# A change to a kernel

A Trainium2 kernel in raw Bass. Each change is traced through the code before it is run; then its result is given, and at the end why.

## The inputs

From the reference program:

~~~python
D_MODEL = 1024
BATCH = 1
SEQ = 512
DEPTH = 1
DEC_BATCH = 8
DEC_SEQ = 1
PAST_LEN = 2048
PAGE_SIZE = 128
EPS = 1e-6
POOL_WINDOWS = (2, 4, 8, 16)
N_POOL_GROUPS = len(POOL_WINDOWS)
D_POOL = D_MODEL
POOL_GROUP = D_POOL // N_POOL_GROUPS
POOL_HIST = max(POOL_WINDOWS) - 1
ATT_GROUPS = ((128, 1), (512, 4), (2048, 16))
N_ATT_GROUPS = len(ATT_GROUPS)
N_SLOTS = 8
HEAD_DIM = 64
N_HEADS = N_ATT_GROUPS * N_SLOTS
D_ATT = N_HEADS * HEAD_DIM
D_ATT_OUT = N_SLOTS * HEAD_DIM
D_FF = 2816
CONV_W = 3
D_IN = D_POOL + 3 * D_ATT + 2 * D_MODEL
IN_SPLITS = (D_POOL, D_POOL + D_ATT, D_POOL + 2 * D_ATT, D_POOL + 3 * D_ATT, D_POOL + 3 * D_ATT + D_MODEL)
kernel_name = 'hybrid_pool_dilated_attn_convffn_step'
_drawn_inputs = setup_inputs
def setup_inputs(seed: int = 0) -> dict:
    key = jax.random.key(seed)
    ks = jax.random.split(key, 28)
    f32 = jnp.float32
    def nrm(k, shape, s=1.0):
        return jax.random.normal(k, shape, f32) * s
    def gain(k):
        return 1.0 + nrm(k, (DEPTH, D_MODEL), 0.05)
    L = [min(win, PAST_LEN) for win, _ in ATT_GROUPS]
    return {
        'x_prompt': nrm(ks[0], (BATCH, SEQ, D_MODEL)),
        'x_sample': nrm(ks[1], (DEC_BATCH, DEC_SEQ, D_MODEL)),
        'c_prompt': nrm(ks[2], (BATCH, D_MODEL)),
        'c_sample': nrm(ks[3], (DEC_BATCH, D_MODEL)),
        'cache_k_w128': nrm(ks[4], (DEPTH, DEC_BATCH, L[0], N_SLOTS, HEAD_DIM)),
        'cache_v_w128': nrm(ks[5], (DEPTH, DEC_BATCH, L[0], N_SLOTS, HEAD_DIM)),
        'cache_k_w512': nrm(ks[6], (DEPTH, DEC_BATCH, L[1], N_SLOTS, HEAD_DIM)),
        'cache_v_w512': nrm(ks[7], (DEPTH, DEC_BATCH, L[1], N_SLOTS, HEAD_DIM)),
        'cache_k_w2048': nrm(ks[8], (DEPTH, DEC_BATCH, L[2], N_SLOTS, HEAD_DIM)),
        'cache_v_w2048': nrm(ks[9], (DEPTH, DEC_BATCH, L[2], N_SLOTS, HEAD_DIM)),
        'state_pool': nrm(ks[10], (DEPTH, DEC_BATCH, POOL_HIST, D_POOL)),
        'state_conv': nrm(ks[11], (DEPTH, DEC_BATCH, CONV_W - 1, 2 * D_FF)),
        'w_ada': nrm(ks[12], (DEPTH, D_MODEL, 6 * D_MODEL), 0.5 * D_MODEL ** -0.5),
        'b_ada': nrm(ks[13], (DEPTH, 6 * D_MODEL), 0.01),
        'g_pre_mix': gain(ks[14]),
        'g_post_mix': gain(ks[15]),
        'g_pre_ffn': gain(ks[16]),
        'g_post_ffn': gain(ks[17]),
        'w_in': nrm(ks[18], (DEPTH, D_MODEL, D_IN), D_MODEL ** -0.5),
        'w_pool_map': nrm(ks[19], (DEPTH, N_POOL_GROUPS, POOL_GROUP, POOL_GROUP), POOL_GROUP ** -0.5),
        'pool_scale': 1.0 + nrm(ks[20], (DEPTH, D_POOL), 0.1),
        'w_proj_pool': nrm(ks[21], (DEPTH, D_POOL, D_MODEL), D_POOL ** -0.5),
        'w_proj_att': nrm(ks[22], (DEPTH, D_ATT_OUT, D_MODEL), D_ATT_OUT ** -0.5),
        'w_out': nrm(ks[23], (DEPTH, D_MODEL, D_MODEL), D_MODEL ** -0.5),
        'w_up': nrm(ks[24], (DEPTH, D_MODEL, 2 * D_FF), D_MODEL ** -0.5),
        'w_conv': nrm(ks[25], (DEPTH, CONV_W, 2 * D_FF), CONV_W ** -0.5),
        'b_conv': nrm(ks[26], (DEPTH, 2 * D_FF), 0.01),
        'w_down': nrm(ks[27], (DEPTH, D_FF, D_MODEL), D_FF ** -0.5),
    }
def setup_inputs(seed=0):
    import zlib
    import numpy as np
    out = dict(_drawn_inputs(seed))
    spreads = {}
    factors = {'b_ada': 3.604, 'g_post_mix': 4.027, 'g_post_ffn': 4.133, 'b_conv': 8.0}
    for name, (base, spread) in spreads.items():
        noise = np.random.default_rng([zlib.crc32(name.encode()), seed]).standard_normal(out[name].shape)
        drawn = base * np.exp(spread * noise) if base else spread * noise
        out[name] = jnp.asarray(drawn.astype(out[name].dtype))
    for name, factor in factors.items():
        out[name] = (out[name] * factor).astype(out[name].dtype)
    return out
~~~

## The kernel

This version passes the check below. Parts that the changes do not touch are left out, as marked.

~~~python
from contextlib import ExitStack
import concourse.bass as bass
from concourse import mybir
F32 = mybir.dt.float32
F32R = mybir.dt.float32r
BF16 = mybir.dt.bfloat16
ALU = mybir.AluOpType
ACT = mybir.ActivationFunctionType
AX_X = mybir.AxisListType.X
P = 128
D = 1024
KT = D // P
TP = 512
NB = 8
TC = TP + NB
HALF = TC // 2
NS, HD = 8, 64
DA = NS * HD
DILS = (1, 4, 16)
NG = len(DILS)
# ... lines 21 to 25 left out
FT = FF // P
EPS = 1e-6
NEG = -1e30
BIG = 3e38
NADA = 6 * KT
MC = NB + 1
# ... lines 32 to 48 left out
SADA = 8
# ... lines 50 to 67 left out
def program(nc, ins, outs):
# ... lines 69 to 72 left out
    with ExitStack() as ctx:
        def sem(name):
            return ctx.enter_context(nc.semaphore(name))
# ... lines 76 to 78 left out
        def region(nbytes):
            at = top[0]
# ... lines 81 to 83 left out
        def put(name, shape, dt, at):
            return nc.alloc_sbuf_tensor_at(name, [P, *shape], dt, offset=at)
        def new(name, shape, dt=F32):
            n = 2 if dt == BF16 else 4
            for s in shape:
                n *= s
            return put(name, shape, dt, region(n))
        FULL = KT * TC * 4
        r_act = region(2 * FULL)
        act_hi, act_lo = put("act_hi", [KT, TC], F32R, r_act), put("act_lo", [KT, TC], F32R, r_act + FULL)
        ffn = put("ffn", [KT, TC], F32, r_act)
        r_x = region(FULL)
        xT = put("xT", [KT, TC], F32, r_x)
# ... lines 97 to 101 left out
        x_rows = put("x_rows", [4, D], F32, r_z)
        xs_rows = put("xs_rows", [D], F32, r_z + FULL)
        c_rows, c_tanh, c_silu = (put(n, [D], F32, r_z + FULL + 4096 * i) for i, n in ((1, "c_rows"), (2, "c_tanh"), (3, "c_silu")))
        r_u = region(FULL)
        uT = put("uT", [KT, TC], F32, r_u)
# ... lines 107 to 114 left out
        ada_rows = new("ada_rows", [2, 2, P])
        r_ada = region(4 * UW * 4)
        vec_rows = put("vec_rows", [3, P], F32, r_ada)
# ... lines 118 to 127 left out
        def ada_slot(s):
            return ada_raw[s if s < SADA else 2 if s == SADA else 8 + s % 2 if s < OADA else 10 + s % 2]
        r_s = top[0]
        S = new("S", [2, 2, 256])
        PT = new("PT", [2, 512])
# ... lines 133 to 138 stand in the diff
        mod = new("mod", [NADA, MC])
        siluT = new("siluT", [KT * MC + 32 - MC])
        fold4 = new("fold4", [MC])
        sel = new("sel", [NG * NB], F32R)
        own_head, own_sample = new("own_head", [NS]), new("own_sample", [NB])
        vec = new("vec", [3 * 88])
        a_m, a_f, gg_m, gg_f = (new(n, [KT, MC]) for n in ("a_m", "a_f", "gg_m", "gg_f"))
        ident, ones = new("ident", [P]), new("ones", [1])
        smpT = new("smpT", [PAIRS, 9, NB])
        u_tail = new("u_tail", [KT, TAIL])
# ... lines 149 to 155 stand in the diff
        picked, stat_t = new("picked", [16, 4]), new("stat_t", [4, 2, 2])
        gap, wgt, share = new("gap", [2, 2, 4]), new("wgt", [2, 2, 4]), new("share", [2, 2, 4])
        total, rtotal = new("total", [2, 4]), new("rtotal", [2, 4])
        small = new("small", [KT, NB])
        seed = new("seed", [14])
# ... lines 161 to 189 left out
        hu_rows = put("hu_rows", [CONV_TAIL, P], F32, r_cv)
        y_rows = put("y_rows", [4, D], F32, r_ff)
        ys_rows = put("ys_rows", [D], F32, r_ff + 16384)
        acc = [psum("acc0", [P, 2, 512]), psum("acc1", [P, 2, 512])]
# ... lines 194 to 206 stand in the diff
            return x.rearrange("p (r a i) -> p a i r", r=NR, a=2)
        def in_time(x):
            return x.rearrange("p a (i r) -> p a i r", r=NR)
        def blk(x, i):
# ... lines 211 to 213 left out
        raw_full = [sem(f"raw_full{i}") for i in range(RAW)]
        ada_in = [sem(f"ada_in{i}") for i in range(8)]
        kS_full = [sem(f"kS_full{i}") for i in range(4)]
        vS_full = sem("vS_full")
        ada_done, ada_rowed, folded, ada_out = sem("ada_done"), sem("ada_rowed"), sem("folded"), sem("ada_out")
        q_split, q_cast, q_out, pr_zeroed, pv_done = sem("q_split"), sem("q_cast"), sem("q_out"), sem("pr_zeroed"), sem("pv_done")
        masks_ready, o_rowed = sem("masks_ready"), sem("o_rowed")
# ... lines 221 to 228 stand in the diff
            sem(x) for x in ("c_tanhed", "c_ready", "silu_turned", "silu_out", "vec_turned", "vec_out"))
        xs_loaded = sem("xs_loaded")
        x_turned, x_out, xs_turned, xs_out, hist_turned, hist_ready = (
            sem(x) for x in ("x_turned", "x_out", "xs_turned", "xs_out", "hist_turned", "hist_ready"))
        squared, summed, mean_ready, std_ready, rooted, rs_ready = (
            sem(x) for x in ("squared", "summed", "mean_ready", "std_ready", "rooted", "rs_ready"))
        xr_ready, gained, us_ready = sem("xr_ready"), sem("gained"), sem("us_ready")
        u_ready, act_ready, act_split, x_upd = sem("u_ready"), sem("act_ready"), sem("act_split"), sem("x_upd")
        v_turned, k_turned, v_nat, k_nat = sem("v_turned"), sem("k_turned"), sem("v_nat"), sem("k_nat")
        v_out, k_out = [sem(f"v_out{g}") for g in range(NG)], [sem(f"k_out{i}") for i in range(2)]
        stepped, maxed, expd, turned, copied, o_taken = (
            sem(x) for x in ("stepped", "maxed", "expd", "turned", "copied", "o_taken"))
        stat_moved, gap_ready, wgt_ready, share_ready, share_spread, o_joined, o_hid, o_lod = (
            sem(x) for x in ("stat_moved", "gap_ready", "wgt_ready", "share_ready", "share_spread", "o_joined", "o_hid", "o_lod"))
        smpT_ready, rows_turned, smp_ready, smp_stored, smp_back, new_rows = (
            sem(x) for x in ("smpT_ready", "rows_turned", "smp_ready", "smp_stored", "smp_back", "new_rows"))
        tail_turned, tail_ready, tail_stored = sem("tail_turned"), sem("tail_ready"), sem("tail_stored")
        pooled_split, mixed_hid, merged, merged_split = sem("pooled_split"), sem("mixed_hid"), sem("merged"), sem("merged_split")
        prod_done, score_sum, smp_in, smp_max, smp_exp = sem("prod_done"), sem("score_sum"), sem("smp_in"), sem("smp_max"), sem("smp_exp")
        o_new_ready, smp_turned, pr_ready, smp_summed, os_hid, os_lod = (
            sem(x) for x in ("o_new_ready", "smp_turned", "pr_ready", "smp_summed", "os_hid", "os_lod"))
        conv_used, conv_turned, ssqd = sem("conv_used"), sem("conv_turned"), sem("ssqd")
        tap1, taps, hu_tailed, gelud, gated, g_hid, g_lod = (
            sem(x) for x in ("tap1", "taps", "hu_tailed", "gelud", "gated", "g_hid", "g_lod"))
        hu_turned, hu_rowed, y_turned, ys_turned, y_ready, ys_ready, y_out = (
            sem(x) for x in ("hu_turned", "hu_rowed", "y_turned", "ys_turned", "y_ready", "ys_ready", "y_out"))
        silu_zeroed, copy_done, rows_done = sem("silu_zeroed"), sem("copy_done"), sem("rows_done")
# ... lines 256 to 263 left out
        def _(sp):
# ... lines 265 to 271 left out
            def ada_load(s):
                if s == SADA:
                    sp.wait_ge(ada_done, 3)
                if s == SADA + 1:
                    sp.wait_ge(ada_done, SADA)
                if s >= SADA + 2:
                    sp.wait_ge(ada_done, s - 1)
                sp.dma_start(ada_slot(s)[:, :, :], block_of(w_ada, ADA[s] * 2 * P, 2 * P)).then_inc(ada_in[s % 8], 16)
# ... lines 280 to 293 left out
                sp.dma_start(rows_of(p, g, 1), vN[:, g, :, :] if g else vN[:, 0, 3, :]).then_inc(v_out[g], 16)
            def store_k(p, g):
                i = p * NG + g
                sp.wait_ge(k_nat, i + 1)
# ... lines 298 to 304 stand in the diff
            for i, n in enumerate(("g_pre_mix", "g_post_mix", "g_pre_ffn", "g_post_ffn", "pool_scale")):
                sp.dma_start(vec_rows[48 + 8 * i:56 + 8 * i, 0, :], rows(ins[n])).then_inc(vec_loaded, 16)
            wc = rows(ins["w_conv"][0])
            sp.dma_start(vec_rows[0:88, 1, :], wc[0:88, :]).then_inc(vec_loaded, 16)
            sp.dma_start(vec_rows[0:44, 2, :], wc[88:132, :]).then_inc(vec_loaded, 16)
            sp.dma_start(vec_rows[44:88, 2, :], rows(ins["b_conv"])).then_inc(vec_loaded, 16)
            def pair_unit(n):
                _, p, k = UNITS[n]
                if k < 9:
                    g, part = divmod(k, 3)
                    at = p * P + (D + part * NG * DA + g * DA)
                elif k < 11:
                    at = p * 2 * P + (k - 9) * P
                else:
                    at = p * 2 * P + (D + 3 * NG * DA + (k - 11) // 2 * D + (k - 11) % 2 * P)
# ... lines 320 to 326 left out
            sp.dma_start(hist_rows[0:NB * POOL_HIST, :], ins["state_pool"][0].rearrange("b t n -> (b t) n")).then_inc(hist_loaded, 16)
# ... lines 328 to 440 left out
                    unit(("down", m, part), tiles(w_down)[:, r0:r1, m * P:(m + 1) * P])
# ... lines 442 to 463 left out
        def _(pool):
# ... lines 465 to 485 left out
            def sum_tiles(base, first):
                for k in range(KT):
                    pool.wait_ge(squared, first + k + 1)
                    if k == 0:
                        pool.tensor_copy(ssq[:, :], sq[:, 0, :]).then_inc(ssqd, 1)
# ... lines 491 to 497 stand in the diff
                evacuated(pool, ("pair", gi, 10))
                t0 = 2 * gi
                step(pool.tensor_copy(u_tail[:, t0:t0 + 2, :], uT[:, t0:t0 + 2, TP - POOL_HIST:TC]))
                for t in (t0, t0 + 1):
                    u = uT[:, t, 0:TP]
                    step(pool.tensor_copy(pw[:, 0, 16:17], uT[:, t, 0:1]))
# ... lines 504 to 522 left out
            for i in range(6):
                pool.wait_ge(kS_full[i % 4], 16 * (i // 4 + 1))
                pool.wait_ge(q_out, 4 * i + 4)
                pool.tensor_tensor(kS[i][:, :, :], kS[i][:, :, :], qB[i % 2][:, :, :], ALU.mult).then_inc(prod_done, 1)
            pool.wait_ge(prod_done, 6)
            pool.memset(prT[:, :, :], 0.0).then_inc(pr_zeroed, 1)
# ... lines 529 to 535 stand in the diff
                    evacuated(pool, ("up", i, half))
                    pool.tensor_copy(hu_tail[:, i + half * FT:i + half * FT + 1, :], he[half][i % 2][:, 2 + TP - 2:2 + TC].unsqueeze(1)).then_inc(hu_tailed, 1)
        @block.scalar
        def _(act):
            def split(n):
                if n >= len(UNITS):
                    return
                act.wait_ge(raw_full[n % RAW], 16 * (n // RAW + 1))
                if n >= HL:
                    act.wait_ge(unit_done, n - HL + 1)
                act.activation(w_hi[:, n % HL, 0:unit_cols(n)], raw[:, n % RAW, 0:unit_cols(n)], ACT.Copy).then_inc(hi_ready, 1)
            def free(s):
                return acc_free[SUM[s] % 2]
            def of(s):
                return accv[SUM[s] % 2]
            act.wait_ge(c_loaded, 32)
            act.activation(c_tanh[0:MC, :], c_rows[0:MC, :], ACT.Tanh, scale=0.5).then_inc(c_tanhed, 1)
# ... lines 553 to 570 stand in the diff
            def modulate(u, a, shift0, before, us, k):
                act.wait_ge(xr_ready, before + k + 1)
                act.activation(u[:, k, 0:TP], u[:, k, 0:TP], ACT.Identity, bias=mod[:, shift0 + k, PROMPT:MC], scale=a[:, k, PROMPT:MC]).then_inc(u_ready, 1)
                act.wait_ge(u_ready, before + k + 1)
# ... lines 575 to 583 stand in the diff
                modulate(uT, a_m, 0, 0, k // 2 + 1, k)
            def step(p, j):
                if 1 <= j <= STEPS:
                    t = p * STEPS + j - 1
                    act.wait_ge(turned, t + 1)
# ... lines 589 to 591 left out
                    act.activation(dst, src, ACT.Copy).then_inc(copied, 1)
# ... lines 593 to 601 left out
            def joined(p):
                act.wait_ge(o_joined, p + 1)
                act.activation(o_hi[:, p, 0:TP], oU[:, 0, :], ACT.Copy).then_inc(o_hid, 1)
# ... lines 605 to 653 left out
            for pos, (what, m) in enumerate(MID):
# ... lines 655 to 662 left out
                if what == "map":
                    for q in range(4):
# ... lines 665 to 669 left out
                        act.activation(halves(mix_hi[:, i, :]), of(("map", i)), ACT.Identity, scale=vec[:, 80 + i:81 + i]).then_inc(mixed_hid, 1)
# ... lines 671 to 676 left out
                def merged_hi(i):
                    act.wait_ge(merged, i + 1)
                    act.activation(act_hi[:, i, :], tha[:, i, :], ACT.Copy).then_inc(act_ready, 1)
# ... lines 680 to 685 left out
                if (what, m) == ("map", 1):
                    act.wait_ge(tail_turned, 1)
                    act.wait_ge(q_cast, 4)
                    act.activation(tail_rows[0:TAIL, :], psT[0:TAIL, :], ACT.Copy).then_inc(tail_ready, 1)
                if (what, m) == ("pp", 7):
                    act.wait_ge(smp_summed, 1)
                    act.activation(o_hi[:, :, TP:TC], psT[:, 0:PAIRS * NB].rearrange("p (a b) -> p a b", a=PAIRS), ACT.Copy).then_inc(os_hid, 1)
            for m in range(8):
                s = ("out", m)
                done(act, ("out", m, 0))
# ... lines 696 to 708 stand in the diff
                modulate(norm_u, a_f, 24, KT, 5, k)
            act.activation(seed[:, 13:14], eps[:, :], ACT.Gelu_apprx_tanh)
            for i in range(FT):
                m = i % 2
# ... lines 713 to 728 left out
                act.activation(g_hi[:, i, :], gm[m][:, :], ACT.Copy).then_inc(g_hid, 1)
            for m in range(8):
                for part in range(3):
                    done(act, ("down", m, part))
                    split(N["down", m, part] + 2)
# ... lines 734 to 740 stand in the diff
                        act.wait_ge(hu_turned, i + 1)
                        act.activation(hu_rows[0:2 * FT, 5 * i:5 * i + 5, :].rearrange("p a b -> p (a b)"), t[0:2 * FT, 0:5 * P], ACT.Copy).then_inc(hu_rowed, 1)
            root(4)
            for k in range(KT):
                act.wait_ge(y_turned, k + 1)
                act.activation(y_rows[:, :, k * P:(k + 1) * P], psT[:, 512 * (k % 2):512 * (k % 2) + 512].rearrange("p (a b) -> p a b", a=4),
                               ACT.Copy).then_inc(y_ready, 1)
            act.wait_ge(ys_turned, 1)
            act.activation(ys_rows[0:NB, :], acc[0][0:NB, :, :].rearrange("p a b -> p (a b)"), ACT.Copy).then_inc(ys_ready, 1)
        @block.vector
        def _(dve):
            n = [0]
            def mark(ins_):
                n[0] += 1
                ins_.then_inc(dve_step, 1)
                return n[0]
            def mine():
                dve.wait_ge(dve_step, n[0])
            def split(n):
                if n >= len(UNITS):
                    return
                dve.wait_ge(hi_ready, n + 1)
                cols = unit_cols(n)
                if n >= HL:
                    dve.wait_ge(unit_done, n - HL + 1)
                dve.tensor_tensor(w_lo[:, n % HL, 0:cols], raw[:, n % RAW, 0:cols], w_hi[:, n % HL, 0:cols].bitcast(F32), ALU.subtract).then_inc(lo_ready, 1)
            def free(s):
                return acc_free[SUM[s] % 2]
            def of(s):
                return accv[SUM[s] % 2]
            def ada_evac(s):
# ... lines 772 to 782 stand in the diff
                return dve.scalar_tensor_tensor(dst[:, k0:k0 + nk, :], mod[:, scale0 + k0:scale0 + k0 + nk, :], plus, v, ALU.add, ALU.mult)
            dve.memset(siluT[:, KT * MC:], 0.0).then_inc(silu_zeroed, 1)
            dve.wait_ge(c_tanhed, 1)
            dve.scalar_tensor_tensor(c_silu[0:MC, :], c_tanh[0:MC, :], 1.0, c_rows[0:MC, :], ALU.add, ALU.mult).then_inc(c_ready, 1)
            dve.wait_ge(pool_k, 1)
            dve.tensor_reduce(fold4[:, :], ident[:, :].rearrange("p (j c) -> p c j", j=4)[:, 0:MC, :], AX_X, ALU.add)
# ... lines 789 to 791 left out
            dve.tensor_reduce(own_sample[bs, :], ident[bs, bs].rearrange("p (b h) -> p b h", h=NS), AX_X, ALU.add).then_inc(masks_ready, 1)
            mark(dve.tensor_reduce(ind4[:, 0, :], ident[:, :].rearrange("p (a b) -> p b a", b=4), AX_X, ALU.add))
            mine()
            mark(dve.tensor_scalar(ind4[:, 1, :], ind4[:, 0, :], -NEG, NEG, ALU.mult, ALU.add))
            mine()
            mark(dve.tensor_copy(near[:, :].rearrange("p (i r) -> p i r", r=NR), ident[:, :].unsqueeze(2).to_broadcast([P, P, NR])))
# ... lines 798 to 811 stand in the diff
                mark(dve.scalar_tensor_tensor(h, v, -0.5, r0, ALU.mult, ALU.mult))
                mine()
                mark(dve.tensor_tensor(nrm[:, 4, :], h, r0, ALU.mult))
                mine()
                dve.scalar_tensor_tensor(r1, nrm[:, 4, :], 1.5, r0, ALU.add, ALU.mult).then_inc(rooted, 1)
            def lo_of(u, k, base):
# ... lines 818 to 843 stand in the diff
                win = 2 ** (gi + 1)
                at = gi // 2 * 512 + gi % 2 * 240
                src = psT[:, at:at + 240].rearrange("p (k b t) -> p k b t", k=2, b=NB)[:, :, :, 16 - win:]
                ins_ = dve.tensor_reduce(hist_sum[:, 2 * gi:2 * gi + 2, :], src, AX_X, ALU.add)
# ... lines 848 to 974 left out
            for pos, (what, m) in enumerate(MID):
# ... lines 976 to 1015 left out
                if what == "pa":
                    for q in range(2):
# ... lines 1018 to 1025 left out
                        dve.scalar_tensor_tensor(v, v, 1.0, of(("pa", i)), ALU.add, ALU.mult).then_inc(free(("pa", i)), 1)
# ... lines 1027 to 1030 left out
            for j in range(2):
                src = psT[:, 512 * j:512 * j + NB * 2 * FT].rearrange("p (b m) -> p b m", b=NB)
                w = vec[:, 88 + 44 * j:132 + 44 * j].unsqueeze(1).to_broadcast([P, NB, 2 * FT])
                dve.tensor_tensor(cst[:, j, :].rearrange("p (b m) -> p b m", b=NB), src, w, ALU.mult).then_inc(conv_used, 1)
            dve.wait_ge(conv_used, 2)
            mark(dve.tensor_tensor(hsc[:, :, :].rearrange("p b m -> p (b m)"), cst[:, 0, :], cst[:, 1, :], ALU.add))
            mark(dve.memset(ssq[:, :], 0.0))
            mine()
            def add_square(s, base, m):
                evacuated(dve, s)
                if m:
                    dve.wait_ge(ssqd, base + m)
# ... lines 1043 to 1049 stand in the diff
                    modulation(OADA + m - 5)
            def post_norm(src, gg, roots):
                inverse_root(roots)
                dve.wait_ge(rs_ready, roots)
                mark(dve.tensor_tensor(small[:, :, :], src[:, :, TP:TC], rs_s(roots).unsqueeze(1).to_broadcast([P, KT, NB]), ALU.mult))
                mine()
# ... lines 1056 to 1058 left out
                for k in range(KT):
                    mark(dve.scalar_tensor_tensor(src[:, k, 0:TP], src[:, k, 0:TP], gg[:, k, PROMPT:MC], rs_p(roots), ALU.mult, ALU.mult))
                    mine()
                    dve.tensor_tensor(xT[:, k, 0:TP], xT[:, k, 0:TP], src[:, k, 0:TP], ALU.add).then_inc(x_upd, 1)
            modulation(OADA + 3)
            post_norm(mixT, gg_m, 2)
            dve.wait_ge(ada_out, OADA + 4)
# ... lines 1066 to 1075 left out
            for k in range(KT + 2):
                if k < KT:
                    dve.tensor_tensor(norm_u[:, k, 0:TP], xT[:, k, 0:TP], rs_p(3), ALU.mult).then_inc(xr_ready, 1)
# ... lines 1079 to 1082 left out
            for i in range(FT):
                m = i % 2
                for half in range(2):
# ... lines 1086 to 1091 left out
                    dve.scalar_tensor_tensor(c[:, 0:TP], h[:, 1:1 + TP], w1, c[:, 0:TP], ALU.mult, ALU.add).then_inc(tap1, 1)
                    dve.wait_ge(tap1, e + 1)
                    dve.scalar_tensor_tensor(c[:, 0:TP], h[:, 0:TP], w0, c[:, 0:TP], ALU.mult, ALU.add).then_inc(taps, 1)
                    split(N[s] + 2)
                dve.wait_ge(gelud, i + 1)
                dve.wait_ge(taps, 2 * i + 2)
                dve.tensor_tensor(gm[m][:, :], gm[m][:, :], cv[1][m][:, :], ALU.mult).then_inc(gated, 1)
                dve.wait_ge(g_hid, i + 1)
                dve.tensor_tensor(g_lo[:, i, :], gm[m][:, :], g_hi[:, i, :].bitcast(F32), ALU.subtract).then_inc(g_lod, 1)
# ... lines 1101 to 1107 stand in the diff
            def blocks(s, slot, pairs, hi, lo, first=True, last=True):
                b = SUM[s] % 2
                for i, (blk_, t) in enumerate(pairs):
                    wh, wl = w_hi[:, slot, blk_ * P:(blk_ + 1) * P], w_lo[:, slot, blk_ * P:(blk_ + 1) * P]
                    for j, (w, x) in enumerate(((wh, hi), (wh, lo), (wl, hi))):
                        for half in range(2):
                            ins_ = pe.matmul(acc[b][:, half, 0:HALF], w, x[:, t, half * HALF:(half + 1) * HALF],
                                             start=first and i == 0 and j == 0, stop=last and i == len(pairs) - 1 and j == 2)
                return ins_
            def ready(u):
                pe.wait_ge(lo_ready, N[u] + 1)
                return N[u] % HL
# ... lines 1120 to 1123 left out
            def first_bank_read():
                if put_in["scores"]:
                    pe.wait_ge(maxed, put_in["scores"])
                if put_in["adas"]:
                    pe.wait_ge(ada_rowed, put_in["adas"])
            def second_bank_read():
                if put_in["scores"]:
                    pe.wait_ge(maxed, put_in["scores"])
                if put_in["values"]:
                    pe.wait_ge(o_taken, put_in["values"])
                if put_in["folds"]:
                    pe.wait_ge(ada_out, put_in["folds"])
                if put_in["stats"]:
# ... lines 1137 to 1152 stand in the diff
            pe.wait_ge(c_ready, 1)
# ... lines 1154 to 1167 stand in the diff
                    ins_ = pe.matmul(psR[:, j:j + 1], ssq[:, at:at + P], ones[:, :], start=True, stop=True)
                ins_.then_inc(summed, 1)
            def spread(n):
                pe.wait_ge(rooted, n)
# ... lines 1172 to 1209 stand in the diff
                ins_ = pe.transpose(psT[:, at:at + NB * POOL_HIST], hist_rows[0:NB * POOL_HIST, k * P:(k + 1) * P],
                                    ident[0:NB * POOL_HIST, 0:NB * POOL_HIST])
            ins_.then_inc(hist_turned, 1)
            def step(p, j):
                t, i = p * STEPS + j, j - 2
                if j < STEPS:
# ... lines 1216 to 1223 left out
                    for c in range(1 if j < 4 else 2):
                        for h in range(2):
                            rows = slice(64 * h, 64 * h + 64)
                            at = 512 * h
# ... lines 1228 to 1279 left out
            def spread_shares(p):
# ... lines 1281 to 1284 left out
                for g in range(2):
                    for b in range(4):
                        for h in range(2):
                            at = 512 * g + b * P
# ... lines 1289 to 1354 left out
            def sample_values():
                pe.wait_ge(pr_ready, 1)
                for i in range(6):
                    g, h = divmod(i, 2)
                    pe.wait_ge(vS_full, 96)
                    for j in range(4):
                        b = 4 * h + j
                        at = (NB * NS - NS) + (NB * NS - NS) * b
# ... lines 1363 to 1371 left out
            for pos, (what, m) in enumerate(MID):
# ... lines 1373 to 1391 left out
                if what == "pp":
# ... lines 1393 to 1402 left out
                    blocks(("pp", m), slot, [(i, i) for i in range(KT // 2, KT)], mix_hi, mix_lo, first=False).then_inc(unit_done, 1)
# ... lines 1404 to 1407 left out
                if what == "pa":
                    if m == 0:
                        pe.wait_ge(os_lod, 1)
                    for q in range(2):
                        take(("pa", 2 * m + q))
                        ins_ = blocks(("pa", 2 * m + q), slot, [(2 * kt + q, kt) for kt in range(4)], o_hi, o_lo)
                        ins_.then_inc(unit_done if q else part_done, 1)
            pe.wait_ge(conv_loaded, 16)
            for j in range(2):
                for b in range(NB):
                    at = 512 * j + b * 2 * FT
                    ins_ = pe.transpose(psT[:, at:at + 2 * FT], conv_rows[0:2 * FT, 2 * b + j, :], ident[0:2 * FT, 0:2 * FT])
            ins_.then_inc(conv_turned, 1)
            for m in range(8):
                slot = ready(("out", m, 0))
                take(("out", m))
                if m == 0:
                    pe.wait_ge(merged_split, 8)
                blocks(("out", m), slot, [(i, i) for i in range(KT)], act_hi, act_lo).then_inc(unit_done, 1)
                if m >= 4:
# ... lines 1428 to 1439 stand in the diff
            for i in range(FT):
                for half in range(2):
                    s = ("up", i, half)
                    slot = ready(s)
                    take(s)
                    if i == 0 and half == 0:
                        for k in range(KT):
                            pe.wait_ge(act_split, 8 + k + 1)
# ... lines 1448 to 1450 left out
                    ins_.then_inc(unit_done, 1)
            for m in range(8):
                for part in range(3):
# ... lines 1454 to 1459 left out
                    t0 = 8 * part
                    blocks(("down", m), slot, [(i, t0 + i) for i in range(min(8, FT - t0))], g_hi, g_lo, first=part == 0, last=part == 2).then_inc(unit_done, 1)
                if m == 5:
                    pe.wait_ge(hu_tailed, 2 * FT)
                    for j in range(CONV_TAIL):
                        t, at = (psS, psT)[j // 5], j % 5 * P
# ... lines 1466 to 1472 stand in the diff
            for k in range(KT):
                pe.wait_ge(x_upd, KT + k + 1)
                if k >= 2:
                    pe.wait_ge(y_ready, k - 1)
                for t in range(4):
                    at = 512 * (k % 2) + t * P
# ... lines 1479 to 1483 left out
def kernel(**inputs):
# ... lines 1485 to 1488 left out
    arrays, ins = {}, {}
    for name, a in inputs.items():
        a = np.ascontiguousarray(a)
        arrays[f"in_{name}"] = a
        ins[name] = nc.dram_tensor(f"in_{name}", a.shape, mybir.dt.from_np(a.dtype), kind="ExternalInput").ap()
    names = []
    def out(name, *shape):
        names.append(f"out_{name}")
        return nc.dram_tensor(f"out_{name}", shape, F32, kind="ExternalOutput").ap()
# ... lines 1498 to 1505 left out
~~~

## The check

Each version is built for the chip and then run in the instruction-level simulator with its race detector on. The run must end, and the outputs must be finite and agree with the reference within bounds. A version can fail by a data race, a semaphore race, a deadlock, NaN or inf, wrong values, a read of memory that it has not written, or a refusal by the build. The simulator fills memory that was never written with NaN and refuses most reads of bytes that still belong to an earlier tile.

## Change 1, to the kernel above

~~~diff
--- before.py
+++ after.py
@@ -133,6 +133,7 @@
         oU = new("oU", [2, TP])
         mask = new("mask", [4, P], BF16)
         region(1600)
+        x_sq = put("x_sq", [2, D], F32, r_s)
         sq, ssq = put("sq", [2, TC], F32, r_s), put("ssq", [TC], F32, r_s + 2 * TC * 4)
         r_pw = region(2 * (16 + TP) * 4)
         pw = put("pw", [2, 16 + TP], F32, r_pw)
@@ -149,7 +150,7 @@
         hist_sum = new("hist_sum", [KT, NB])
         inv_count = new("inv_count", [16])
         eps = new("eps", [1])
-        nrm = new("nrm", [6, 5])
+        nrm, x_sum = new("nrm", [6, 5]), new("x_sum", [5])
         ind4 = new("ind4", [2, 4])
         near = new("near", [TP])
         stat = new("stat", [2, 2, 2, 4])
@@ -194,13 +195,14 @@
         psS = psum("psS", [P, 1024])
         psT = psum("psT", [P, 1024])
         psA, psO, psM, psE = psS[:, 256:512], psS[:, 768:896], psS[:, 896:896 + 2 * MC], psS[:, 928:992]
+        psA_first, psM_first = [psA, psS[:, 512:768]], [psS[:, 896 + 2 * MC * i:896 + 2 * MC * (i + 1)] for i in range(2)]
         psR = acc[1][:, 0, 400:405]
         accv = [a[:, :, 0:HALF] for a in acc]
         roots = {1: psT, 2: psS, 3: psS, 4: psS}
         def rs_p(n):
             return roots[n][:, 0:TP]
         def rs_s(n):
-            return roots[n][:, TP + P - NB:TP + P]
+            return roots[n][:, TP:TP + NB] if n == 1 else roots[n][:, TP + P - NB:TP + P]
         def halves(x):
             return x.rearrange("p (a b) -> p a b", a=2)
         def by_class(x):
@@ -221,8 +223,9 @@
         hi_ready, lo_ready = sem("hi_ready"), sem("lo_ready")
         unit_done, part_done = sem("unit_done"), sem("part_done")
         acc_free = [sem("acc_free0"), sem("acc_free1")]
-        c_loaded, vec_loaded, x_loaded, hist_loaded, conv_loaded = (
-            sem(x) for x in ("c_loaded", "vec_loaded", "x_loaded", "hist_loaded", "conv_loaded"))
+        c_loaded, vec_loaded, hist_loaded, conv_loaded = (
+            sem(x) for x in ("c_loaded", "vec_loaded", "hist_loaded", "conv_loaded"))
+        x_loaded, x_summed = [sem(f"x_loaded{t}") for t in range(4)], sem("x_summed")
         pool_k, pool_step, pooled = sem("pool_constants"), sem("pool_step"), sem("pooled")
         dve_step = sem("dve_step")
         c_tanhed, c_ready, silu_turned, silu_out, vec_turned, vec_out = (
@@ -298,7 +301,8 @@
                 sp.dma_start(rows_of(p, g, 0), kN[:, i % 2, :, :] if g else kN[:, i % 2, 0, :]).then_inc(k_out[i % 2], 16)
             sp.dma_start(c_rows[0:NB, :], ins["c_sample"]).then_inc(c_loaded, 16)
             sp.dma_start(c_rows[NB:MC, :], ins["c_prompt"]).then_inc(c_loaded, 16)
-            sp.dma_start(x_rows[:, :, :], ins["x_prompt"][0].rearrange("(t p) n -> p t n", p=P)).then_inc(x_loaded, 16)
+            for t in range(4):
+                sp.dma_start(x_rows[:, t, :], ins["x_prompt"][0, t * P:(t + 1) * P]).then_inc(x_loaded[t], 16)
             sp.dma_start(xs_rows[0:NB, :], ins["x_sample"].rearrange("b t n -> (b t) n")).then_inc(xs_loaded, 16)
             rows = lambda x: x.rearrange("a (m c) -> (a m) c", c=P)
             sp.dma_start(vec_rows[0:48, 0, :], rows(ins["b_ada"])).then_inc(vec_loaded, 16)
@@ -491,7 +495,6 @@
                     else:
                         pool.wait_ge(ssqd, base + k)
                         pool.tensor_tensor(ssq[:, :], ssq[:, :], sq[:, k % 2, :], ALU.add).then_inc(ssqd, 1)
-            sum_tiles(0, 0)
             for gi in range(4):
                 win = 2 ** (gi + 1)
                 evacuated(pool, ("pair", gi, 9))
@@ -529,7 +532,7 @@
             for i in range(8):
                 evacuated(pool, ("pa", i))
                 pool.tensor_tensor(tha[:, i, :], tha[:, i, :], thp[:, i, :], ALU.add).then_inc(merged, 1)
-            sum_tiles(16, KT)
+            sum_tiles(8, 0)
             pool.wait_ge(tail_stored, 32)
             for i in range(FT):
                 for half in range(2):
@@ -553,18 +556,14 @@
             act.wait_ge(silu_turned, 1)
             act.activation(siluT[:, 0:KT * MC].rearrange("p (k c) -> p k c", k=KT), acc[1][:, 0, 0:KT * MC].rearrange("p (k c) -> p k c", k=KT),
                            ACT.Copy, scale=0.5).then_inc(silu_out, 1)
+            for i in range(8):
+                t, k0 = i // 2, i % 2 * 4
+                act.wait_ge(x_turned, i + 1)
+                act.activation(xT[:, k0:k0 + 4, t * P:(t + 1) * P], psT[:, 512 * (i % 2):512 * (i % 2) + 512].rearrange("p (a b) -> p a b", a=4), ACT.Copy).then_inc(x_out, 1)
             act.wait_ge(xs_turned, 1)
             act.activation(xT[:, :, TP:TC], acc[0][:, 1, 256:256 + KT * NB].rearrange("p (a b) -> p a b", a=KT), ACT.Copy).then_inc(xs_out, 1)
             act.wait_ge(vec_turned, 1)
             act.activation(vec[:, :], acc[1][:, 1, 0:3 * 88], ACT.Copy).then_inc(vec_out, 1)
-            act.wait_ge(xs_out, 1)
-            for k in range(KT):
-                act.wait_ge(x_turned, k + 1)
-                act.activation(xT[:, k, 0:TP], psT[:, 512 * (k % 2):512 * (k % 2) + 512], ACT.Copy).then_inc(x_out, 1)
-                act.wait_ge(x_out, k + 1)
-                if k >= 2:
-                    act.wait_ge(ssqd, k - 1)
-                act.activation(sq[:, k % 2, :], xT[:, k, :], ACT.Square).then_inc(squared, 1)
             def root(n):
                 act.wait_ge(mean_ready, n)
                 act.activation(nrm[:, 1, :], nrm[:, 0, :], ACT.Sqrt).then_inc(std_ready, 1)
@@ -575,9 +574,9 @@
                 act.wait_ge(us_ready, us)
                 act.activation(act_hi[:, k, :], u[:, k, :], ACT.Copy).then_inc(act_ready, 1)
             root(1)
-            act.activation(seed[:, 12:13], eps[:, :], ACT.Tanh)
             split(0)
             split(1)
+            act.activation(seed[:, 12:13], eps[:, :], ACT.Tanh)
             for k in range(KT):
                 if k % 2 == 0:
                     act.wait_ge(gained, k // 2 + 1)
@@ -696,13 +695,13 @@
                 split(N["out", m, 0] + 2)
                 act.activation(halves(mixT[:, m, :]), of(s), ACT.Copy, scale=0.5)
                 if m >= 2:
-                    act.wait_ge(ssqd, 8 + m - 1)
+                    act.wait_ge(ssqd, m - 1)
                 act.activation(halves(sq[:, m % 2, :]), of(s), ACT.Square, scale=0.5).then_inc(free(s), 1)
             root(2)
             for k in range(KT):
                 act.wait_ge(x_upd, k + 1)
                 if k >= 2:
-                    act.wait_ge(ssqd, 16 + k - 1)
+                    act.wait_ge(ssqd, 8 + k - 1)
                 act.activation(sq[:, k % 2, :], xT[:, k, :], ACT.Square).then_inc(squared, 1)
             root(3)
             for k in range(KT):
@@ -734,7 +733,7 @@
                 s = ("down", m)
                 act.activation(halves(ffn[:, m, :]), of(s), ACT.Copy)
                 if m >= 2:
-                    act.wait_ge(ssqd, 24 + m - 1)
+                    act.wait_ge(ssqd, 16 + m - 1)
                 act.activation(halves(sq[:, m % 2, :]), of(s), ACT.Square).then_inc(free(s), 1)
                 if m == 5:
                     for i, t in enumerate((psS, psT)):
@@ -772,11 +771,11 @@
                 dve.wait_ge(ada_done, s + 1)
                 if s >= 2:
                     dve.wait_ge(folded, s - 1)
-                dve.tensor_copy(ada_rows[:, s % 2, :, :].rearrange("p a b -> p (a b)"), psA).then_inc(ada_rowed, 1)
+                dve.tensor_copy(ada_rows[:, s % 2, :, :].rearrange("p a b -> p (a b)"), psA_first[s % 2] if s < SADA else psA).then_inc(ada_rowed, 1)
             def modulation(s):
-                dve.wait_ge(folded, s + 1)
+                dve.wait_ge(folded, (s | 1) + 1 if s < SADA else s + 1)
                 t0 = 2 * ADA[s]
-                dve.tensor_tensor(mod[:, t0:t0 + 2, :], psM.rearrange("p (a b) -> p a b", b=MC), vec[:, t0:t0 + 2].unsqueeze(2).to_broadcast([P, 2, MC]),
+                dve.tensor_tensor(mod[:, t0:t0 + 2, :], (psM_first[s % 2] if s < SADA else psM).rearrange("p (a b) -> p a b", b=MC), vec[:, t0:t0 + 2].unsqueeze(2).to_broadcast([P, 2, MC]),
                                   ALU.add).then_inc(ada_out, 1)
             def gains(dst, k0, nk, scale0, g0, plus):
                 v = vec[:, g0 + k0:g0 + k0 + nk].unsqueeze(2).to_broadcast([P, nk, MC])
@@ -798,14 +797,24 @@
             dve.wait_ge(pool_k, 2)
             m3 = mask[:, 3, :].rearrange("p (a b) -> p a b", b=4)
             mark(dve.tensor_tensor(m3, m3, ind4[:, 1, :].unsqueeze(1).to_broadcast([P, 32, 4]), ALU.add))
-            dve.wait_ge(vec_out, 1)
-            for s in range(2):
-                ada_evac(s)
-                modulation(s)
+            mark(dve.memset(x_sum[:, :], 1.0))
+            mine()
+            for t in range(4):
+                dve.wait_ge(x_loaded[t], 16)
+                if t >= 2:
+                    dve.wait_ge(x_summed, t - 1)
+                dve.tensor_tensor_reduce(x_sq[:, t % 2, :], x_rows[:, t, :], x_rows[:, t, :], 1.0, 0.0, ALU.mult, ALU.add,
+                                         x_sum[:, t:t + 1]).then_inc(x_summed, 1)
+            dve.wait_ge(xs_loaded, 16)
+            dve.wait_ge(x_summed, 3)
+            dve.tensor_tensor_reduce(x_sq[0:NB, 0, :], xs_rows[0:NB, :], xs_rows[0:NB, :], 1.0, 0.0, ALU.mult, ALU.add, x_sum[0:NB, 4:5]).then_inc(x_summed, 1)
             def inverse_root(n):
                 v, r0, h, r1 = nrm[:, 0, :], nrm[:, 2, :], nrm[:, 3, :], nrm[:, 5, :]
-                dve.wait_ge(summed, n)
-                dve.tensor_scalar(v, psR, 1.0 / D, EPS, ALU.mult, ALU.add).then_inc(mean_ready, 1)
+                if n == 1:
+                    dve.wait_ge(x_summed, 5)
+                else:
+                    dve.wait_ge(summed, n - 1)
+                dve.tensor_scalar(v, x_sum[:, :] if n == 1 else psR, 1.0 / D, EPS, ALU.mult, ALU.add).then_inc(mean_ready, 1)
                 dve.wait_ge(std_ready, n)
                 mark(dve.reciprocal(r0, nrm[:, 1, :]))
                 mine()
@@ -818,26 +827,32 @@
                 dve.wait_ge(act_ready, base + k + 1)
                 dve.tensor_tensor(act_lo[:, k, :], u[:, k, :], act_hi[:, k, :].bitcast(F32), ALU.subtract).then_inc(act_split, 1)
             inverse_root(1)
+            dve.wait_ge(vec_out, 1)
+            for s in range(2):
+                ada_evac(s)
             dve.wait_ge(rs_ready, 1)
+            dve.wait_ge(xs_out, 1)
             mark(dve.tensor_tensor(small[:, :, :], xT[:, :, TP:TC], rs_s(1).unsqueeze(1).to_broadcast([P, KT, NB]), ALU.mult))
-            for k in range(KT):
-                dve.tensor_tensor(uT[:, k, 0:TP], xT[:, k, 0:TP], rs_p(1), ALU.mult).then_inc(xr_ready, 1)
             mine()
-            split(0)
-            split(1)
             for j in range(4):
                 c = slice(2 * j, 2 * j + 2)
-                if j:
-                    for s in (2 * j, 2 * j + 1):
-                        ada_evac(s)
-                        modulation(s)
+                for s in (2 * j, 2 * j + 1):
+                    modulation(s)
                 dve.wait_ge(ada_out, 2 * j + 2)
                 gains(a_m, 2 * j, 2, 8, 48, 1.0).then_inc(gained, 1)
+                for k in (2 * j, 2 * j + 1):
+                    dve.tensor_tensor(uT[:, k, 0:TP], xT[:, k, 0:TP], rs_p(1), ALU.mult).then_inc(xr_ready, 1)
                 dve.wait_ge(gained, j + 1)
                 mark(dve.tensor_tensor(small[:, c, :], small[:, c, :], a_m[:, c, 0:NB], ALU.mult))
                 mine()
                 dve.tensor_tensor(uT[:, c, TP:TC], small[:, c, :], mod[:, c, 0:NB], ALU.add).then_inc(us_ready, 1)
+                if j == 0:
+                    split(0)
+                    split(1)
                 lo_of(uT, 2 * j, 0)
+                if j < 3:
+                    ada_evac(2 * j + 2)
+                    ada_evac(2 * j + 3)
                 lo_of(uT, 2 * j + 1, 0)
             dve.wait_ge(hist_turned, 1)
             for gi in range(4):
@@ -1043,7 +1058,7 @@
                 dve.tensor_tensor(ssq[:, :], ssq[:, :], sq[:, m % 2, :], ALU.add).then_inc(ssqd, 1)
             for m in range(8):
                 split(N["out", m, 0] + 2)
-                add_square(("out", m), 8, m)
+                add_square(("out", m), 0, m)
                 if m >= 4:
                     ada_evac(OADA + m - 4)
                 if m >= 5:
@@ -1101,7 +1116,7 @@
             for m in range(8):
                 for part in range(3):
                     split(N["down", m, part] + 2)
-                add_square(("down", m), 24, m)
+                add_square(("down", m), 16, m)
             post_norm(ffn, gg_f, 4)
         @block.tensor
         def _(pe):
@@ -1137,16 +1152,26 @@
                     pe.wait_ge(gap_ready, put_in["stats"])
             def ada(s):
                 pe.wait_ge(ada_in[s % 8], 16 * (s // 8 + 1))
-                first_bank_read()
+                out = psA
+                if s >= SADA:
+                    first_bank_read()
+                else:
+                    out = psA_first[s % 2]
+                    if s >= 2:
+                        pe.wait_ge(ada_rowed, s - 1)
+                    if s >= 2 and s % 2:
+                        pe.wait_ge(ada_out, s - 1)
                 for k in range(KT):
-                    ins_ = pe.matmul(psA[32 * (k % 4):32 * (k % 4) + 32, :], siluT[:, MC * k:MC * k + 32], ada_slot(s)[:, k, :], start=k < 4, stop=k >= 4)
+                    ins_ = pe.matmul(out[32 * (k % 4):32 * (k % 4) + 32, :], siluT[:, MC * k:MC * k + 32], ada_slot(s)[:, k, :], start=k < 4, stop=k >= 4)
                 ins_.then_inc(ada_done, 1)
                 put_in["adas"] = s + 1
             def fold(s):
-                pe.wait_ge(ada_rowed, s + 1)
-                second_bank_read()
+                pe.wait_ge(ada_rowed, (s | 1) + 1 if s < SADA else s + 1)
+                if s % 2 == 0 or s >= SADA:
+                    second_bank_read()
+                out = psM_first[s % 2] if s < SADA else psM
                 for i in range(2):
-                    ins_ = pe.matmul(psM[:, i * MC:(i + 1) * MC], ada_rows[:, s % 2, i, :], fold4[:, :], start=True, stop=True)
+                    ins_ = pe.matmul(out[:, i * MC:(i + 1) * MC], ada_rows[:, s % 2, i, :], fold4[:, :], start=True, stop=True)
                 ins_.then_inc(folded, 1)
                 put_in["folds"] = s + 1
             pe.wait_ge(pool_k, 1)
@@ -1154,14 +1179,6 @@
             for k in range(KT):
                 ins_ = pe.transpose(acc[1][:, 0, k * MC:(k + 1) * MC], c_silu[0:MC, k * P:(k + 1) * P], ident[0:MC, 0:MC])
             ins_.then_inc(silu_turned, 1)
-            pe.wait_ge(xs_loaded, 16)
-            for k in range(KT):
-                ins_ = pe.transpose(acc[0][:, 1, 256 + k * NB:256 + (k + 1) * NB], xs_rows[0:NB, k * P:(k + 1) * P], ident[0:NB, 0:NB])
-            ins_.then_inc(xs_turned, 1)
-            pe.wait_ge(vec_loaded, 16 * 9)
-            for i in range(3):
-                ins_ = pe.transpose(acc[1][:, 1, 88 * i:88 * i + 88], vec_rows[0:88, i, :], ident[0:88, 0:88])
-            ins_.then_inc(vec_turned, 1)
             def sum_columns():
                 for j in range(5):
                     at = j * P if j < 4 else TC - P
@@ -1172,38 +1189,53 @@
                 for j in range(5):
                     ins_ = pe.transpose(roots[n][:, j * P:(j + 1) * P], nrm[:, 5, j:j + 1].to_broadcast([P, P]), ident[:, :])
                 ins_.then_inc(rs_ready, 1)
-            pe.wait_ge(x_loaded, 16)
+            for i in range(8):
+                t, k0 = i // 2, i % 2 * 4
+                if i % 2 == 0:
+                    pe.wait_ge(x_loaded[t], 16)
+                if i >= 2:
+                    pe.wait_ge(x_out, i - 1)
+                for k in range(4):
+                    at = 512 * (i % 2) + k * P
+                    ins_ = pe.transpose(psT[:, at:at + P], x_rows[:, t, (k0 + k) * P:(k0 + k + 1) * P], ident[:, :])
+                ins_.then_inc(x_turned, 1)
+            pe.wait_ge(xs_loaded, 16)
             for k in range(KT):
-                if k >= 2:
-                    pe.wait_ge(x_out, k - 1)
-                for i in range(4):
-                    at = 512 * (k % 2) + i * P
-                    ins_ = pe.transpose(psT[:, at:at + P], x_rows[:, i, k * P:(k + 1) * P], ident[:, :])
-                ins_.then_inc(x_turned, 1)
-                if k == 5:
-                    pe.wait_ge(silu_out, 1)
-                    pe.wait_ge(silu_zeroed, 1)
-                    ada(0)
-            fold(0)
+                ins_ = pe.transpose(acc[0][:, 1, 256 + k * NB:256 + (k + 1) * NB], xs_rows[0:NB, k * P:(k + 1) * P], ident[0:NB, 0:NB])
+            ins_.then_inc(xs_turned, 1)
+            pe.wait_ge(vec_loaded, 16 * 9)
+            for i in range(3):
+                ins_ = pe.transpose(acc[1][:, 1, 88 * i:88 * i + 88], vec_rows[0:88, i, :], ident[0:88, 0:88])
+            ins_.then_inc(vec_turned, 1)
+            pe.wait_ge(silu_out, 1)
+            pe.wait_ge(silu_zeroed, 1)
+            ada(0)
             ada(1)
-            fold(1)
-            pe.wait_ge(ssqd, 8)
-            pe.wait_ge(vec_out, 1)
-            sum_columns()
             pe.wait_ge(x_out, 8)
             spread(1)
-            first = [ready(("pair", 0, k)) for k in range(2)]
-            for j in range(4):
+            fold(0)
+            fold(1)
+            ada(2)
+            ada(3)
+            def first_units(t):
+                if t == 0:
+                    pe.wait_ge(xs_out, 1)
+                    pe.wait_ge(vec_out, 1)
+                pe.wait_ge(act_split, t + 1)
+                for k in range(2):
+                    ins_ = blocks(("pair", 0, k), ready(("pair", 0, k)), [(t, t)], act_hi, act_lo, first=t == 0, last=t == KT - 1)
+                    if t == KT - 1:
+                        ins_.then_inc(unit_done, 1)
+            for j in range(1, 4):
+                first_units(2 * j - 2)
+                fold(2 * j)
+                fold(2 * j + 1)
+                first_units(2 * j - 1)
                 if j < 3:
-                    for s in (2 * j + 2, 2 * j + 3):
-                        ada(s)
-                        fold(s)
-                for t in (2 * j, 2 * j + 1):
-                    pe.wait_ge(act_split, t + 1)
-                    for k in range(2):
-                        ins_ = blocks(("pair", 0, k), first[k], [(t, t)], act_hi, act_lo, first=t == 0, last=t == KT - 1)
-                        if t == KT - 1:
-                            ins_.then_inc(unit_done, 1)
+                    ada(2 * j + 2)
+                    ada(2 * j + 3)
+            first_units(6)
+            first_units(7)
             pe.wait_ge(hist_loaded, 16)
             for k in range(KT):
                 at = (k % 4) * NB * POOL_HIST + 512 * (k // 4)
@@ -1428,12 +1460,12 @@
                     ada(OADA + m - 4)
                 if m >= 5:
                     fold(OADA + m - 5)
-            pe.wait_ge(ssqd, 16)
+            pe.wait_ge(ssqd, 8)
             sum_columns()
             fold(OADA + 3)
             pe.wait_ge(ada_rowed, OADA + 4)
             spread(2)
-            pe.wait_ge(ssqd, 24)
+            pe.wait_ge(ssqd, 16)
             sum_columns()
             pe.wait_ge(ada_out, OADA + 4)
             spread(3)
@@ -1466,7 +1498,7 @@
                         ins_ = pe.transpose(t[0:2 * FT, at:at + P], hu_tail[:, :, j], ident[:, :])
                         if j % 5 == 4:
                             ins_.then_inc(hu_turned, 1)
-            pe.wait_ge(ssqd, 32)
+            pe.wait_ge(ssqd, 24)
             sum_columns()
             pe.wait_ge(hu_rowed, 2)
             spread(4)
~~~

### Trace

1. Hunks in order.
 - `x_sq` [2,1024] F32 at `r_s`; `x_sum` [5].
 - `psA_first` (`psS` 256:512 and 512:768), `psM_first` (`psS` 896:914 and 914:932); `rs_s(1)` becomes columns 512:520 of `psT`.
 - Semaphores: four `x_loaded`, plus `x_summed`. SP splits the x load by t.
 - Pool drops `sum_tiles(0, 0)`; the later call becomes `sum_tiles(8, 0)`.
 - ACT evacuates x transposes by token tile, before xs and vec, and drops the first squares; the Tanh seed moves; `ssqd` bases fall by 8.
 - DVE: new evacuation/modulation addresses, row sums of squares, new first-phase order, bases 0 and 16.
 - PE: bank-alternating `ada`, paired `fold`, reordered prologue, `first_units`, `ssqd` 8/16/24.

2. `x_sq` space. It takes 8192 bytes from `r_s`: `S` is 2·2·256·4 = 4096 and `PT` is 4096, so it ends exactly where `oU` starts, and `mask` lies beyond that. Later users of S and PT come after the norm, which waits `x_summed` 5. `x_sum` adds 32 bytes (20, rounded up by `region`).

3. Row sums. t=0 writes slot 0 and t=1 slot 1; t=2 waits `x_summed` 1, t=3 waits 2, the sample op waits 3 before reusing slot 0. All increments are by DVE, whose queue is strict FIFO. `memset(x_sum, 1.0)` is followed by `mine()`. Column 4 has partitions 8..127 equal to 1.0, so the root there is finite and no unwritten byte is read. `inverse_root(1)` waits for 5. Inputs are both in SBUF at the same start partition. The `tensor_tensor_reduce` argument order (scale 1.0, seed 0.0, mult, add, accumulator) is not settled by any printed signature.

4. Are the sums at the right tokens? `x_rows[:, t, :]` holds token 128t+p, as `psR` column j held. `spread` transposes the broadcast column, so `psT[:, j*P+p]` = value of partition p. Samples were partitions 120..127 through `at = TC - P`; now they are 0..7, and `rs_s(1)` reads 512:520. Roots 2 to 4 still use `sum_columns` and the old slice. Consistent.

5. x transposes. i=0: t=0, k0=0, bank 0 of `psT`; i=1: bank 1; i=2 waits `x_out` 1; i=7 waits 6. ACT waits `x_turned` i+1 and writes `xT[:, k0:k0+4, t*P:...]`, shape [P,4,128], matching the rearranged 512 columns. Every k and t is covered. PE then waits `x_out` 8 before `spread(1)` writes `psT`. DVE reads xT after `rs_ready`, which follows that wait, and samples after `xs_out`.

6. Prologue cycle? PE's x, xs and vec transposes depend on loads and ACT only. ACT does silu, x, xs, vec in the same order as PE, then `root(1)`. DVE sends `mean_ready` from loads alone. PE does `ada(0)`, `ada(1)`, then `spread(1)` waits `rooted` 1; DVE evacuates 0 and 1 before waiting `rs_ready`, and those need `ada_done` 1 and 2. No cycle.

7. Bank conflicts in ada/fold. `fold(0)` writes bank 1 of `psS`; evacuation of s=1 reads that bank. `(0|1)+1` = 2 evacuations are awaited. `modulation(0)` reads bank 1 while `fold(1)` could write it, but it waits `folded` 2. `ada(2)` writes bank 0 after `ada_rowed` 1. `ada(3)` writes bank 1 after `ada_rowed` 2 and `ada_out` 2, so both modulations have been read. `fold(2)` waits `ada_rowed` 4 and, by `second_bank_read`, `ada_out` 2; `fold(3)` skips it, but no DVE read of bank 1 can start before `folded` 4.
 - Middle trip: `ada(5)` waits `ada_rowed` 4 and `ada_out` 4. Last: `fold(7)` waits 8.
 - s=8 returns to `psA` with `first_bank_read` needing `ada_rowed` 8. `psE` overlaps `psM_first[1]`, but `second_bank_read` needs `ada_out` 8 first.

8. Written bits. `ada(odd)` starts k=0..3 in four quadrants, then accumulates k=4..7 there; no fold intervenes on PE, where matmuls complete in order. The Trainium skill's PSUM page says a start clears bits and not data over the bank in the written quadrants, so the folds' finished values survive until DVE reads them.

9. `ada_rows` reuse: evacuation 2 waits `folded` 1 and 3 waits 2; 8 waits 7, which covers fold 6 in the same slot.

10. Main loop for cycles. DVE j=0: modulations 0 and 1 need `folded` 2; then gains, uT 0 and 1, samples, splits, `lo_of(0)`, evacuations 2 and 3, `lo_of(1)`. PE needs `ada_out` 2 for `ada(3)`, then `act_split` 1, then `ada_rowed` 4, then `act_split` 2, then `ada(4)`, and `ada(5)` needing `ada_out` 4. DVE modulations 2 and 3 need only `folded` 4, already issued. j=2: `first_units(4)` needs 5 splits, which precede evacuations 6 and 7; `fold(6)` and `fold(7)` follow. At j=3 no evacuation remains and units 6 and 7 close. ACT needs `gained` j+1, `xr_ready` k+1 and `us_ready` j+1, all issued before `lo_of(2j)`. ACT's `split(0)` and `split(1)` precede its `modulate`, so DVE's splits are fed.

11. Accumulators. Unit 0 and unit 1 interleave in `acc[0]` and `acc[1]`, as `SUM` was already used. `first_units(0)` waits `xs_out` and `vec_out`, whose reads were in those banks; `silu_out` is waited earlier. DVE still waits `vec_out` before evacuations and modulations, hence before vec is read.

12. Counts. `ssqd`: out 1..8, `sum_tiles(8, 0)` 9..16, down 17..24; ACT waits m-1, 8+k-1, 16+m-1 agree, and PE waits 8, 16, 24. `squared` now comes only from the eight later squares, so `first` = 0 is right. `summed` is incremented three times and `inverse_root(n)` waits n-1.

13. Could the removed Pool/ACT squares have ordered something else? The `uT` reads by Pool remain behind `evacuated(pool, ("pair", gi, 9))`. `sq` is next written in the out phase over S and PT, with unchanged waits.

14. New DVE reads of `x_rows` and `xs_rows`: could a writer of `r_z` come after PE's read only? The aliases of `r_z` and SP's waits are partly left out. Compute that follows the norm is ordered after `x_summed`; an early DMA into that region cannot be judged. The same holds for `vec_rows` in `r_ada`, still read before `vec_turned`.

15. Weighing. No printed line gives a fault. The riskiest new access is `ada(3)` in bank 1 beside DVE's `psM_first` reads, closed by `pe.wait_ge(ada_out, s - 1)`. Remaining doubt is the new reduce instruction and unseen aliases of `r_z`. The forecast is a pass.

Verdict before the run: it passes the check (chance of passing: 76 in 100).

### Result

The version passed the check. It also gave the right result on a Trainium2 chip.

## Why change 1 passed

A near version failed with a data race:

~~~text
PsumBankConflict: PSUM bank conflict (core 0): DVE READ(psS) and the earlier PE WRITE(psS) both use PSUM bank 5, partitions 0-31, and nothing orders them: the earlier instruction is PE instruction #76 and engine DVE is only synchronized with PE instructions through #74.
Prior Instruction I-4537 :  PE Matmult out=[dt.float32@psS_set+923:[[1024, 128], [1, 9]]] in=[dt.float32@fold4_98_set:[[9, 128], [1, 9]], dt.float32@ada_rows_71_set+384:[[512, 128], [1, 128]]] start_tensor_calc=True stop_tensor_calc=True tile_size=(128, 128) tile_position=(0, 0)  update:S[folded]++1
[cut]
~~~

From that version to this one:

~~~diff
--- before.py
+++ after.py
@@ -774,5 +774,5 @@
                 dve.tensor_copy(ada_rows[:, s % 2, :, :].rearrange("p a b -> p (a b)"), psA_first[s % 2] if s < SADA else psA).then_inc(ada_rowed, 1)
             def modulation(s):
-                dve.wait_ge(folded, s + 1)
+                dve.wait_ge(folded, (s | 1) + 1 if s < SADA else s + 1)
                 t0 = 2 * ADA[s]
                 dve.tensor_tensor(mod[:, t0:t0 + 2, :], (psM_first[s % 2] if s < SADA else psM).rearrange("p (a b) -> p a b", b=MC), vec[:, t0:t0 + 2].unsqueeze(2).to_broadcast([P, 2, MC]),
~~~

The easiest place to break is the second bank of `psS`. It holds both fold results, `psS[:, 896:914]` and `psS[:, 914:932]`, and PE issues `fold(0)` and `fold(1)` back to back. `modulation(0)` reads the first result. With `dve.wait_ge(folded, s + 1)` it starts at `folded` 1, while `fold(1)` may still be writing.

The near version's message shows this. The earlier write starts at `psS_set+923`, which is 896 + 18 + 9, the second matmul of an odd fold. DVE was synchronized through #74 only, two instructions before #76. The pair is likely `modulation(0)` against `fold(1)`; the message does not name the DVE instruction. The columns are disjoint, but the Trainium skill's PSUM page decides: two engines must not touch one bank and quadrant at once, whatever the address.

Here `(s | 1) + 1 if s < SADA else s + 1` makes both modulations wait for 2, 4, 6 or 8, so both folds of the pair have finished. The next PE write to that bank, `ada(3)`, waits `pe.wait_ge(ada_out, s - 1)`, that is 2, after both reads. `fold(2)` waits `ada_rowed` 4. In the original kernel `fold(1)` came after `ada(1)`, and every fold called `second_bank_read()`, which from `fold(1)` on waits on `ada_out`.

The trace in hindsight. Step 7 decided it: `modulation(0)` "waits `folded` 2", the line the near version lacked.

False words:
- Step 7, "no DVE read of bank 1 can start before `folded` 4": `ada_evac(3)` reads `psS[:, 512:768]` after `ada_done` 4 and `folded` 2. `fold(2)`'s wait for `ada_rowed` 4 closes it.
- Step 6, "from loads alone": DVE first waits `c_tanhed` 1 and `pool_k` 2. "loads and ACT only": PE first waits `pool_k` 1 and DVE's `c_ready` 1. There is still no cycle.
- Step 13, "unchanged waits": the threshold fell from `8 + m - 1` to `m - 1`.

Step 14 and `SUM` in step 11 rested on left-out lines. The run settles step 3's argument order and, for this build, the `r_z` aliases.

To carry over. When a change issues two PE writes to one PSUM bank and quadrant back to back, with no wait between them, check that another engine's read of the first result waits for the second write too, even at disjoint columns, and that the next write to that bank and quadrant waits for both reads.
